# A change to a kernel

A Trainium2 kernel in Tile. Each change is traced through the code before it is run; then its result is given, and at the end why.

## The inputs

From the reference program:

~~~python
D_MODEL = 2048
BATCH = 1
SEQ = 512
DEPTH = 1
MIX_WIDTH = D_MODEL
ATTN_WIDTH = MIX_WIDTH // 2
SSM_WIDTH = MIX_WIDTH - ATTN_WIDTH
ATTN_HEAD_DIM = 128
ATTN_HEADS = ATTN_WIDTH // ATTN_HEAD_DIM
MOBA_BLOCK = 256
MOBA_TOPK = 3
Q_CHUNK = 32
SSM_HEAD_DIM = 64
SSM_HEADS = SSM_WIDTH // SSM_HEAD_DIM
SSM_GROUPS = 2
SSM_HEADS_PER_GROUP = SSM_HEADS // SSM_GROUPS
SSM_STATE = 128
SSM_CONV = 4
SSD_CHUNK = 128
XBC_WIDTH = SSM_WIDTH + 2 * SSM_GROUPS * SSM_STATE
IN_COLS = 3 * ATTN_WIDTH + SSM_WIDTH + XBC_WIDTH + SSM_HEADS
SPLIT_POINTS = (ATTN_WIDTH, 2 * ATTN_WIDTH, 3 * ATTN_WIDTH,
                3 * ATTN_WIDTH + SSM_WIDTH, 3 * ATTN_WIDTH + SSM_WIDTH + XBC_WIDTH)
D_FF = 5632
FFN_CONV = 3
EPS = 1e-6
kernel_name = "hymba_moba_ssd_convglu"
_drawn_inputs = setup_inputs
def setup_inputs(seed: int = 0) -> dict:
    key = jax.random.key(seed)
    ks = jax.random.split(key, 17)
    def nrm(k, shape, scale):
        return jax.random.normal(k, shape, jnp.float32) * scale
    x = nrm(ks[0], (BATCH, SEQ, D_MODEL), 1.0)
    norm1_w = 1.0 + nrm(ks[1], (DEPTH, D_MODEL), 0.02)
    w_in = nrm(ks[2], (DEPTH, D_MODEL, IN_COLS), D_MODEL ** -0.5)
    q_norm_w = 1.0 + nrm(ks[3], (DEPTH, ATTN_HEAD_DIM), 0.02)
    k_norm_w = 1.0 + nrm(ks[4], (DEPTH, ATTN_HEAD_DIM), 0.02)
    ssm_conv_w = nrm(ks[5], (DEPTH, SSM_CONV, XBC_WIDTH), SSM_CONV ** -0.5)
    ssm_conv_b = nrm(ks[6], (DEPTH, XBC_WIDTH), 0.02)
    dt0 = jnp.exp(jax.random.uniform(ks[7], (DEPTH, SSM_HEADS), jnp.float32,
                                     minval=math.log(1e-3), maxval=math.log(1e-1)))
    dt_bias = dt0 + jnp.log(-jnp.expm1(-dt0))
    a_log = jnp.log(jax.random.uniform(ks[8], (DEPTH, SSM_HEADS), jnp.float32, minval=1.0, maxval=16.0))
    d_skip = 1.0 + nrm(ks[9], (DEPTH, SSM_HEADS), 0.1)
    ssm_norm_w = 1.0 + nrm(ks[10], (DEPTH, SSM_WIDTH), 0.02)
    w_out = nrm(ks[11], (DEPTH, MIX_WIDTH, D_MODEL), MIX_WIDTH ** -0.5)
    norm2_w = 1.0 + nrm(ks[12], (DEPTH, D_MODEL), 0.02)
    w_up = nrm(ks[13], (DEPTH, D_MODEL, 2 * D_FF), D_MODEL ** -0.5)
    ffn_conv_w = nrm(ks[14], (DEPTH, FFN_CONV, 2 * D_FF), FFN_CONV ** -0.5)
    ffn_conv_b = nrm(ks[15], (DEPTH, 2 * D_FF), 0.02)
    w_down = nrm(ks[16], (DEPTH, D_FF, D_MODEL), D_FF ** -0.5)
    return {"x": x, "norm1_w": norm1_w, "w_in": w_in, "q_norm_w": q_norm_w, "k_norm_w": k_norm_w,
            "ssm_conv_w": ssm_conv_w, "ssm_conv_b": ssm_conv_b, "dt_bias": dt_bias, "a_log": a_log,
            "d_skip": d_skip, "ssm_norm_w": ssm_norm_w, "w_out": w_out, "norm2_w": norm2_w,
            "w_up": w_up, "ffn_conv_w": ffn_conv_w, "ffn_conv_b": ffn_conv_b, "w_down": w_down}
def setup_inputs(seed=0):
    import zlib
    import numpy as np
    out = dict(_drawn_inputs(seed))
    spreads = {}
    factors = {'norm1_w': 2.95,
     'q_norm_w': 8.0,
     'k_norm_w': 8.0,
     'ssm_conv_b': 3.015,
     'ssm_norm_w': 4.67,
     'norm2_w': 4.558,
     'ffn_conv_b': 4.542,
     'd_skip': 24.324}
    for name, (base, spread) in spreads.items():
        noise = np.random.default_rng([zlib.crc32(name.encode()), seed]).standard_normal(out[name].shape)
        drawn = base * np.exp(spread * noise) if base else spread * noise
        out[name] = __import__('jax').numpy.asarray(drawn.astype(out[name].dtype))
    for name, factor in factors.items():
        out[name] = (out[name] * factor).astype(out[name].dtype)
    return out
~~~

## The kernel

This version passes the check below. Parts that the changes do not touch are left out, as marked.

~~~python
import math
from contextlib import ExitStack
import concourse.bass as bass
import concourse.tile as tile
from concourse import mybir
from concourse._compat import with_exitstack
import concourse._compat as _compat
def _warn_once_fixed(msg, *args, **kwargs):
    kwargs.pop("level", None)
    pass
_compat.warn_once_per_call_stack = _warn_once_fixed
_compat.log.warn_once_per_call_stack = _warn_once_fixed
try:
    import concourse.bass as _b
    _b.log.warn_once_per_call_stack = _warn_once_fixed
except Exception:
    pass
F32 = mybir.dt.float32
F32R = mybir.dt.float32r
BF = mybir.dt.bfloat16
AF = mybir.ActivationFunctionType
OP = mybir.AluOpType
AX = mybir.AxisListType
D = 2048
S = 512
NK = D // 128
DH = 128
NH = 8
FF = 5632
NF = FF // 128
EPS = 1e-6
W_OFF, X_OFF, F_OFF = 20, 36, 4
HALF = 288
NEG = -1e30
_PC, _n = {}, 0
for _name, _w in (("nw1", 16), ("nw2", 16), ("sw", 8), ("qw", 1), ("kw", 1), ("dtb", 16),
                  ("alog", 16), ("dskip", 16), ("scw", 48), ("scb", 12)):
    _PC[_name] = _n
    _n += _w
NPC = _n
_PC["fcw"], _PC["fcb"], NPF = 0, 264, 352
OT = [x for j in range(8) for x in (j, j + 8)]
PASSES = [(0, 7), (7, 8), (15, 7)]
KT1, KT3, K11, KT2, K21, K22, KT4 = range(7)
PLACE = [4, 5, 0, 6, 2, 3, 7]
KIND = {"P5": KT1, "P7": KT3, "P1": K11, "P6": KT2, "P2": K21, "P3": K22, "P4": KT4}
def plan():
    L = []
    def fm(c0):
        L.extend(("fm", c0, h) for h in range(2))
    XB = 4096
    L.extend(("wide", XB, k) for k in range(0, NK, 2))
    fm(XB + 1024), fm(XB + 1280)
    L.extend(("z0", h, k) for h in range(2) for k in range(0, NK, 2))
    def pair(p):
        h = 2 * p
        fm(h * DH), fm(1024 + h * DH), fm(h * DH + DH)
        L.extend(("v", p, k) for k in range(0, NK, 4))
        fm(1024 + h * DH + DH)
    pair(0), pair(1)
    for i in range(4):
        fm(XB + 512 + i * 128)
    fm(XB + 1024 + 128), fm(XB + 1280 + 128)
    L.extend(("wide", 3072 + 512, k) for k in range(0, NK, 2))
    pair(2), pair(3)
    return L
OK_ORDER = list(range(8, 16)) + list(range(8))
def layout(x, norm1_w, w_in, q_norm_w, k_norm_w, ssm_conv_w, ssm_conv_b, dt_bias, a_log,
           d_skip, ssm_norm_w, w_out, norm2_w, w_up, ffn_conv_w, ffn_conv_b, w_down):
    import numpy as np
    c = np.ascontiguousarray
    xT = c(x[0].T.reshape(NK, 128, S))
    W = w_in[0].reshape(NK, 128, -1)
    def pack(blk):
        return blk.transpose(1, 0, 2).reshape(128, -1)
    wi, wz = [], []
    for kind, a, k in plan():
        if kind == "fm":
            wi.append(pack(W[k * 8:k * 8 + 8, :, a:a + 128]))
        elif kind == "wide":
            wi.append(pack(W[k:k + 2, :, a:a + 512]))
        elif kind == "v":
            wi.append(pack(W[k:k + 4, :, 2048 + a * 256:2048 + a * 256 + 256]))
        else:
            blk = W[k:k + 2]
            if a == 0:
                blk = np.concatenate([blk[:, :, 3072:3072 + 248], blk[:, :, 5632:5648]], axis=2)
            else:
                blk = blk[:, :, 3072 + 248:3072 + 512]
            wz.append(pack(blk))
    wi, wz = c(np.stack(wi)), c(np.stack(wz))
    Wo = w_out[0].reshape(NK, 128, NK, 128)
    first = [np.concatenate([Wo[OK_ORDER[k:k + 2], :, t] for t in OT[:4]], axis=2) for k in range(0, NK, 2)]
    wo = c(np.stack([pack(f) for f in first]
                    + [pack(Wo[OK_ORDER[k:k + 8], :, t]) for t in OT[4:] for k in (0, 8)]))
    Wu = w_up[0].reshape(2, 8, 128, 2, FF // 128, 128)
    wu = c(Wu.transpose(4, 3, 0, 2, 1, 5).reshape(-1, 128, 1024))
    Wd = w_down[0].reshape(NF // 2, 2, 128, NK // 2, 2, 128)
# ... lines 99 to 101 left out
    def put(name, arr, pp=pp):
        pp[:, _PC[name]:_PC[name] + arr.shape[1]] = arr
    put("nw1", norm1_w[0].reshape(16, 128).T)
    put("nw2", norm2_w[0].reshape(16, 128).T)
    put("sw", ssm_norm_w[0].reshape(8, 128).T)
    put("qw", q_norm_w[0][:, None])
    put("kw", k_norm_w[0][:, None])
    for n, a in (("dtb", dt_bias), ("alog", a_log), ("dskip", d_skip)):
        put(n, np.broadcast_to(a[0][None], (128, 16)))
    put("scw", ssm_conv_w[0].reshape(4, 12, 128).transpose(2, 1, 0).reshape(128, 48))
    put("scb", ssm_conv_b[0].reshape(12, 128).T)
    put("fcw", ffn_conv_w[0].reshape(3, 88, 128).transpose(2, 1, 0).reshape(128, 264), pf)
    put("fcb", ffn_conv_b[0].reshape(88, 128).T, pf)
    return {"xT": xT, "wi": wi, "wz": wz, "wo": wo, "wu": wu, **{"wd%d" % p: c(w) for p, w in enumerate(wds)}, "pp": pp, "pf": pf}
class Paced:
    def __init__(self, eng, key, clk):
        self.eng, self.key, self.clk = eng, key, clk
    def cost(self, name, out, args):
        n = 1
        for d in out.shape[1:]:
            n *= d
        if self.key == "pe":
            if name == "transpose":
                return 0.11
            return (max(n * 1.7, 200) if args[0].dtype == F32 else max(n * 0.42, 55)) / 1000
        if self.key == "act":
            return 0.2 + 0.84 * n / 1000
        if self.key == "pool":
            return 0.5 + 0.17 * n
        if name in ("tensor_scalar", "tensor_copy"):
# ... lines 132 to 135 left out
    def __getattr__(self, name):
        fn = getattr(self.eng, name)
        def call(out, *args, **kw):
            c = self.clk
            t = c[self.key]
            if c["last"][0] != self.key and self.key != "pe":
                t = max(t, c["last"][1])
            c[self.key] = t + self.cost(name, out, args)
            c["last"] = (self.key, c[self.key])
            return fn(out, *args, **kw)
        return call
@with_exitstack
def body(ctx, tc, xT, wi, wz, wo, wu, wd0, wd1, wd2, pp, pf, outT, dbg={}):
    nc = tc.nc
    clk = {"pe": 0.0, "act": 0.0, "dve": 0.0, "pool": 0.0, "last": ("pe", 0.0)}
    V, A_, T, G = (Paced(e, k, clk) for e, k in
                   ((nc.vector, "dve"), (nc.scalar, "act"), (nc.tensor, "pe"), (nc.gpsimd, "pool")))
    consts = ctx.enter_context(tc.tile_pool(name="consts", bufs=1))
    pstack = ExitStack()
    psum = pstack.enter_context(tc.tile_pool(name="psum", bufs=4, space=bass.MemoryType.PSUM))
    dram = ctx.enter_context(tc.tile_pool(name="scratch", bufs=1, space=bass.MemoryType.DRAM))
    ab, cw, work = ExitStack(), ExitStack(), ExitStack()
    wpool = ab.enter_context(tc.tile_pool(name="w", bufs=3))
    abp = ab.enter_context(tc.tile_pool(name="ab", bufs=1))
    cpool = cw.enter_context(tc.tile_pool(name="c", bufs=1, side="right"))
    wk = work.enter_context(tc.tile_pool(name="work", bufs=1, side="right"))
    ctx.enter_context(tc.manual_schedule())
    def acc_tile():
        return psum.tile([128, 512], F32, name="acc", bufs=5)
    def sm_tile():
        return psum.tile([128, 512], F32, name="sm", bufs=3)
    RW = 1024
    BEHIND = 2.5
    pieces = []
    raw_q = []
    state = {"dma": 0, "split": 0}
    def add_chunk(src, width, cuts, uses):
        ci = len(raw_q)
        raw_q.append((src, width))
        o = 0
        for w, u in zip(cuts, uses):
            pieces.append((ci, o, w, u))
            o += w
    raws, his, ready = {}, {}, {}
    def issue_dma(upto):
        while state["dma"] <= min(upto, len(raw_q) - 1):
            ci = state["dma"]
            src, width = raw_q[ci]
            r = wpool.tile([128, RW], F32, name="raw")
            if ci == 0:
                nc.sync.dma_start(r[:, :512], src[:, :512])
                nc.sync.dma_start(r[:, 512:width], src[:, 512:])
            else:
                nc.sync.dma_start(r[:, :width], src)
            raws[ci] = r
            state["dma"] += 1
    def issue_split(upto):
        while state["split"] <= min(upto, len(pieces) - 1):
# ... lines 194 to 196 left out
            h, l = (wpool.tile([128, 640], F32R, name=n)[:, W_OFF:] for n in ("hi", "lo"))
# ... lines 198 to 208 left out
    def dump(n, ap):
        if n in dbg:
            nc.sync.dma_start(dbg[n], ap)
    A, B = ([abp.tile([128, S + 64], F32R, name="%s%d" % (n, k))[:, X_OFF:X_OFF + S] for k in range(NK)]
            for n in "AB")
    C = [cpool.tile([128, S], F32, name=f"C{k}") for k in range(NK)]
    par = consts.tile([128, NPC], F32, name="par")
    identf = consts.tile([128, 128], F32, name="identf")
    identb = consts.tile([128, 128], BF, name="identb")
    tri = consts.tile([128, 128], F32, name="tri")
    ones = consts.tile([128, 128], F32, name="ones")
    maskb = consts.tile([128, 256], BF, name="maskb")
    rbc = consts.tile([128, S], F32, name="rbc")
    rstd = consts.tile([128, 4], F32, name="rstd")
    epsms = consts.tile([128, 4], F32, name="epsms")
    nhalf = consts.tile([128, 8], F32, name="nhalf")
    ebase = consts.tile([128, 1], F32, name="ebase")
    ea_log = consts.tile([128, 16], F32, name="ea_log")
    def pc(name, i=0, n=1):
        o = _PC[name] + i
        return (p2["par"] if name[0] == "f" else par)[:, o:o + n]
    def make_consts():
# ... lines 231 to 235 left out
        G.affine_select(tri, tri, pattern=[[1, 128]], base=0, channel_multiplier=-1,
                        compare_op=OP.is_ge, fill=0.0)
        G.affine_select(identf, identf, pattern=[[1, 128]], base=0, channel_multiplier=-1,
                        compare_op=OP.is_equal, fill=0.0)
# ... lines 240 to 242 left out
        V.memset(maskb[:, 128:], NEG)
    def stat_mm(ssq, p=None):
        p = sm_tile() if p is None else p
        for t in range(4):
            T.matmul(p[:, t:t + 1], ssq[:, t * 128:(t + 1) * 128], ones[:, 0:1], start=True, stop=True)
        V.tensor_scalar(rstd, p[:, 0:4], 1.0 / D, EPS, op0=OP.mult, op1=OP.add)
    def stat_bc(p=None):
        p = sm_tile() if p is None else p
        for t in range(4):
            T.transpose(p[:, t * 128:(t + 1) * 128], rstd[:, t:t + 1].to_broadcast([128, 128]), identf)
        A_.activation(rbc, p, AF.Copy)
    def g_norm1(ssq):
        yield
        stat_mm(ssq)
        V.tensor_scalar(epsms, rstd, EPS, None, op0=OP.mult)
        G.tensor_tensor(rstd, rstd, nhalf[:, 0:4], op=OP.pow)
        G.tensor_tensor(ea_log, ebase.to_broadcast([128, 16]), pc("alog", 0, 16), op=OP.pow)
        yield
        stat_bc()
        st["n1"] = True
    def tmp():
        return wk.tile([128, 516], F32, name="t", bufs=5)
    u_t = wk.tile([128, 516], F32, name="u")
    st = {}
    gens = []
    def spawn(g, urgent=False):
        step([g, 0.0, urgent, 0])
    def step(e):
# ... lines 271 to 286 left out
        elif say == "later":
            e[2] = False
    def advance(force=False):
        for e in list(gens):
            e[3] += 1
            ready_ = clk["pe"] >= e[1]
            if force or (e[2] and (ready_ or e[3] > 1)) or \
                    (ready_ and max(clk["act"], clk["dve"]) < clk["pe"] + BEHIND):
                step(e)
    locks = set()
    def lock(n):
        while n in locks:
            yield
        locks.add(n)
    def ssm_group(g):
        return dict(xs=wk.tile([128, 4, 512], F32, name="xs"),
                    Bf=wk.tile([128, S], F32, name="Bf"), Bt=wk.tile([128, 4, 128], F32, name="Bt"),
                    Cf=wk.tile([128, S], F32, name="Cf"), sz=wk.tile([128, 4, 512], F32, name="sz"))
    def g_conv(acc, ci, sg, kind, fi):
        V.tensor_tensor(u_t[:, 3:515], acc, rbc, op=OP.mult)
        t = tmp()
# ... lines 308 to 326 left out
    dtr = wk.tile([128, 4, 16], F32, name="dtr")
    loga = wk.tile([128, 4, 16], F32, name="loga")
    def g_dt():
# ... lines 330 to 332 left out
        xde = wk.tile([128, 512], F32, name="xde")
        na, e, s, s2, q = (xde[:, i * 64:(i + 1) * 64] for i in range(5))
        V.scalar_tensor_tensor(na, d, -1.0, d, op0=OP.mult, op1=OP.min)
        G.tensor_tensor(e, ebase.to_broadcast([128, 64]), na, op=OP.pow)
        for _ in range(4):
            yield
        V.tensor_scalar(s, e, 2.0, None, op0=OP.add)
        V.reciprocal(s, s)
        V.tensor_tensor(s, e, s, op=OP.mult)
        V.tensor_tensor(s2, s, s, op=OP.mult)
# ... lines 343 to 345 left out
        V.scalar_tensor_tensor(q, q, 1.0, s, op0=OP.add, op1=OP.mult)
        V.tensor_scalar(d, d, 0.0, None, op0=OP.max)
        V.scalar_tensor_tensor(d, q, 2.0, d, op0=OP.mult, op1=OP.add)
# ... lines 349 to 351 left out
    def g_ssm(g, sg):
        while "dt" not in st or "sz%d" % g not in st:
            yield
        hs = slice(g * 8, g * 8 + 8)
        acs = wk.tile([128, 4, 8], F32, name="acs")
        ex = wk.tile([128, 3, 4, 8], F32, name="ex")
        la = wk.tile([128, 4, 8], F32, name="la")
        V.tensor_copy(la, loga[:, :, hs])
        yield
        p = sm_tile()
        for i, m in enumerate((tri, ones)):
            T.matmul(p[:, i * 32:(i + 1) * 32], m, la.rearrange("p a b -> p (a b)"), start=True, stop=True)
        fl = lambda i: ex[:, i].rearrange("p a b -> p (a b)")
        V.tensor_copy(acs.rearrange("p a b -> p (a b)"), p[:, :32])
        V.tensor_copy(fl(2), p[:, 32:64])
        V.tensor_copy(fl(0), p[:, :32])
        V.tensor_tensor(fl(1), fl(2), fl(0), op=OP.subtract)
        A_.activation(ex, ex, AF.Exp)
        h = wk.tile([128, 512], F32, name="h")
        yield
        pr = sm_tile()
        T.transpose(pr[:32, :128], acs.rearrange("p a b -> p (a b)"), identf)
        row = wk.tile([32, 128], F32, name="row")
        V.tensor_copy(row, pr[:32, :128])
        drow = dram.tile([4, 8, 128], F32, name="drow%d" % g)
        nc.sync.dma_start(drow.rearrange("a b c -> (a b) c"), row)
        pb = sm_tile()
        for c in range(4):
            cs = slice(c * 128, (c + 1) * 128)
            T.matmul(pb[:, cs], sg["Bf"][:, cs], sg["Cf"][:, cs], start=True, stop=True)
        cbm = sg["Bf"].rearrange("p (a b) -> p a b", a=4)
        V.tensor_tensor(cbm, pb.rearrange("p (a b) -> p a b", a=4), tri[:, None, :].to_broadcast([128, 4, 128]),
                        op=OP.mult)
        bc = lambda x: x[:, :, None].to_broadcast([128, 8, 64])
        hv = lambda x: x.rearrange("p (a b) -> p a b", a=8)
        for c in range(4):
            cs = slice(c * 128, (c + 1) * 128)
            E = [wk.tile([128, 4, 128], F32, name="E", bufs=2) for _ in range(2)]
            for i in range(2):
                nc.sync.dma_start(E[i], drow[c:c + 1, 4 * i:4 * i + 4, :].to_broadcast([128, 4, 128]))
            yield
            yield
            for hh in range(8):
                V.tensor_scalar(E[hh // 4][:, hh % 4, :], E[hh // 4][:, hh % 4, :],
                                acs[:, c, hh:hh + 1], 0.0, op0=OP.subtract, op1=OP.min)
            for i in range(2):
                A_.activation(E[i], E[i], AF.Exp)
            yield
            xdt = wk.tile([128, 512], F32, name="xdt")
            xde = wk.tile([128, 512], F32, name="xde")
            V.tensor_tensor(hv(xdt), hv(sg["xs"][:, c, :]), bc(dtr[:, c, hs]), op=OP.mult)
            for i in range(2):
                V.tensor_tensor(E[i], E[i], cbm[:, c:c + 1, :].to_broadcast([128, 4, 128]), op=OP.mult)
            if c < 3:
                V.tensor_tensor(hv(xde), hv(xdt), bc(ex[:, 1, c, :]), op=OP.mult)
            yield
            yield
            pd = sm_tile()
            for hh in range(8):
                T.matmul(pd[:, hh * 64:(hh + 1) * 64], E[hh // 4][:, hh % 4, :],
                         xdt[:, hh * 64:(hh + 1) * 64], start=True, stop=True)
            y = wk.tile([128, 512], F32, name="y")
            V.tensor_tensor(hv(y), hv(sg["xs"][:, c, :]), bc(pc("dskip", g * 8, 8)), op=OP.mult)
            V.tensor_tensor(y, y, pd, op=OP.add)
            if c > 0:
                po = sm_tile()
                T.matmul(po, sg["Cf"][:, cs], h, start=True, stop=True)
                t = tmp()[:, :S]
                V.tensor_tensor(hv(t), hv(po), bc(ex[:, 0, c, :]), op=OP.mult)
                V.tensor_tensor(y, y, t, op=OP.add)
            if c < 3:
                ps = sm_tile()
                T.matmul(ps, sg["Bt"][:, c, :], xde, start=True, stop=True)
                if c == 0:
                    A_.activation(h, ps, AF.Copy)
                else:
                    V.tensor_tensor(hv(h), hv(h), bc(ex[:, 2, c, :]), op=OP.mult)
                    V.tensor_tensor(h, h, ps, op=OP.add)
            yield
            V.tensor_tensor(y, y, sg["sz"][:, c, :], op=OP.mult)
            t = tmp()[:, :S]
            ss = wk.tile([128, 1], F32, name="ss", bufs=2)
            A_.activation(t, y, AF.Square, accum_out=ss)
            V.tensor_scalar(ss, ss, 1.0 / 512, EPS, op0=OP.mult, op1=OP.add)
            G.tensor_tensor(ss, ss, nhalf[:, 0:1], op=OP.pow)
            V.tensor_scalar(y, y, ss, None, op0=OP.mult)
            yield
            yield
            pt = sm_tile()
            for f in range(4):
                T.transpose(pt[:, f * 128:(f + 1) * 128], y[:, f * 128:(f + 1) * 128], identf)
            for f in range(4):
                i = g * 4 + f
                A_.activation(C[8 + i][:, cs], pt[:, f * 128:(f + 1) * 128], AF.Copy, scale=pc("sw", i))
        st["ssm%d" % g] = True
    def g_q(acc, hd):
        qh = wk.tile([128, S], F32R, name="qh", bufs=2)
        ql = wk.tile([128, S], F32R, name="ql", bufs=2)
        A_.activation(qh, acc, AF.Copy, scale=pc("qw"))
        V.scalar_tensor_tensor(ql, acc, pc("qw"), qh.bitcast(F32), op0=OP.mult, op1=OP.subtract)
        sq = tmp()[:, :S]
        A_.activation(sq, acc, AF.Square)
        hd["q"] = (qh, ql)
        yield "soon"
        scq = wk.tile([128, 4], F32, name="scq", bufs=3)
        p = sm_tile()
        for t in range(4):
            T.matmul(p[:, t:t + 1], sq[:, t * 128:(t + 1) * 128], ones[:, 0:1], start=True, stop=True)
        V.scalar_tensor_tensor(scq, p[:, 0:4], 1.0 / DH, epsms, op0=OP.mult, op1=OP.add)
        G.tensor_tensor(scq, scq, nhalf[:, 0:4], op=OP.pow)
        V.tensor_scalar(scq, scq, DH ** -0.5, None, op0=OP.mult)
        hd["scq"] = scq
    def g_head(acc, hd):
        kt = wk.tile([128, S], F32, name="kt")
        A_.activation(kt, acc, AF.Copy, scale=pc("kw"))
        sq = tmp()[:, :S]
        A_.activation(sq, acc, AF.Square)
        yield "soon"
        rk = wk.tile([128, 4], F32, name="rk", bufs=2)
        p = sm_tile()
        for t in range(4):
            T.matmul(p[:, t:t + 1], sq[:, t * 128:(t + 1) * 128], ones[:, 0:1], start=True, stop=True)
        V.scalar_tensor_tensor(rk, p[:, 0:4], 1.0 / DH, epsms, op0=OP.mult, op1=OP.add)
        G.tensor_tensor(rk, rk, nhalf[:, 0:4], op=OP.pow)
        yield "later"
        yield from lock("kh")
        p = sm_tile()
        for t in range(4):
            T.transpose(p[:, t * 128:(t + 1) * 128], rk[:, t:t + 1].to_broadcast([128, 128]), identf)
        kh = wk.tile([128, S], F32R, name="kh")
        kl = wk.tile([128, S], F32R, name="kl")
        V.tensor_tensor(kt, kt, p, op=OP.mult)
        A_.activation(kh, kt, AF.Copy)
        V.tensor_tensor(kl, kt, kh.bitcast(F32), op=OP.subtract)
        qh, ql = hd["q"]
        for half in range(2):
            yield
            w = 256 * (half + 1)
            nb_ = half + 1
            Pt = [wk.tile([128, 512], F32, name="P", bufs=2) for _ in range(nb_)]
            def pv(i):
                return Pt[i][:, :w] if half else Pt[0][:, i * 256:(i + 1) * 256]
            ps = [sm_tile() for _ in range(nb_)]
            def sv(i):
                return ps[i][:, :w] if half else ps[0][:, i * 256:(i + 1) * 256]
            mx = wk.tile([128, 2], F32, name="mx", bufs=2)
            sm = wk.tile([128, 2], F32, name="sum", bufs=2)
            nb = wk.tile([128, 2], F32, name="nb", bufs=2)
            for i in range(2):
                qs = slice((2 * half + i) * 128, (2 * half + i + 1) * 128)
                T.matmul(sv(i), qh[:, qs], kh[:, :w], start=True, stop=False)
                T.matmul(sv(i), qh[:, qs], kl[:, :w], start=False, stop=False)
                T.matmul(sv(i), ql[:, qs], kh[:, :w], start=False, stop=False)
                o = w - 256 + 128 * i
                T.matmul(sv(i)[:, o:], identb, maskb[:, :w - o], start=False, stop=True)
                if half:
                    V.reduce_max(mx[:, i:i + 1], sv(i), axis=AX.X)
            if not half:
                V.reduce_max(mx, ps[0].rearrange("p (a b) -> p a b", a=2), axis=AX.X)
            V.scalar_tensor_tensor(nb, mx, -1.0, hd["scq"][:, 2 * half:2 * half + 2], op0=OP.mult, op1=OP.mult)
            for i in range(2):
                t = 2 * half + i
                A_.activation(pv(i), sv(i), AF.Exp, bias=nb[:, i:i + 1], scale=hd["scq"][:, t:t + 1],
                              accum_out=sm[:, i:i + 1])
            V.reciprocal(sm, sm)
            for i in range(2):
                V.tensor_scalar(pv(i), pv(i), sm[:, i:i + 1], None, op0=OP.mult)
            if half:
                locks.discard("kh")
            yield
            yield from lock("PT")
            ph = wk.tile([128, 4, 256], F32R, name="PTh")
            pl = wk.tile([128, 4, 256], F32R, name="PTl")
            for b2 in range(nb_):
                p = sm_tile()
                for b in range(2):
                    for i in range(2):
                        T.transpose(p[:, b * 256 + i * 128:b * 256 + (i + 1) * 128],
                                    pv(i)[:, (2 * b2 + b) * 128:(2 * b2 + b + 1) * 128], identf)
                hv = ph[:, 2 * b2:2 * b2 + 2, :].rearrange("p a b -> p (a b)")
                A_.activation(hv, p, AF.Copy)
                V.tensor_tensor(pl[:, 2 * b2:2 * b2 + 2, :].rearrange("p a b -> p (a b)"), p,
                                hv.bitcast(F32), op=OP.subtract)
            yield
            while "v" not in hd["pair"]:
                yield
            vh, vl = hd["pair"]["v"]
            po = sm_tile()
            hc = slice((hd["i"] % 2) * 128, (hd["i"] % 2) * 128 + 128)
            nkb = 2 * nb_
            for b in range(nkb):
# ... lines 543 to 545 left out
            locks.discard("PT")
            A_.activation(C[hd["i"]][:, half * 256:(half + 1) * 256], po[:, :256], AF.Copy)
        st["head%d" % hd["i"]] = True
    def mm3(out, ah, al, bh, bl, first, last):
        T.matmul(out, ah, bh, start=first, stop=False)
        T.matmul(out, ah, bl, start=False, stop=False)
        T.matmul(out, al, bh, start=False, stop=last)
    def fm_uses(R, k0, nks, nk_tot, box, done):
        uses = []
        for nk in nks:
            def use(h, l, k0=k0, nk=nk):
                if k0 == 0:
                    box["acc"] = acc_tile()
                for kk in range(nk):
                    k = k0 + kk
                    rh, rl = R(k)
                    mm3(box["acc"], h[:, kk * 128:(kk + 1) * 128], l[:, kk * 128:(kk + 1) * 128], rh, rl,
                        k == 0, k == nk_tot - 1)
                if k0 + nk == nk_tot:
                    done(box["acc"])
            uses.append(use)
            k0 += nk
        return uses
    def wide_use(R, k, box, done, pre=None):
        def use(h, l):
            if pre is not None:
                pre(k)
            if k == 0:
                box["acc"] = [acc_tile() for _ in range(4)]
            rh, rl = R(k)
            for t in range(4):
                ts_ = slice(t * 128, (t + 1) * 128)
                mm3(box["acc"][t], h[:, ts_], l[:, ts_], rh, rl, k == 0, k == NK - 1)
                if k == NK - 1:
                    done(t, box["acc"][t])
        return use
    def tok_use(k0, nk, cols, box, done):
        pitch = HALF if cols == 264 else cols
        def use(h, l):
            if k0 == 0:
                box["acc"] = [acc_tile() for _ in range(4)]
            edge = k0 == 0 or k0 + nk == NK
            order = [(kk, t) for t in range(4) for kk in range(nk)] if edge else \
                    [(kk, t) for kk in range(nk) for t in range(4)]
            for kk, t in order:
                k = k0 + kk
                ts_ = slice(t * 128, (t + 1) * 128)
                cc = slice(kk * pitch, kk * pitch + cols)
                o = box["acc"][t][:, :cols]
                T.matmul(o, A[k][:, ts_], h[:, cc], start=k == 0, stop=False)
                T.matmul(o, A[k][:, ts_], l[:, cc], start=False, stop=False)
                T.matmul(o, B[k][:, ts_], h[:, cc], start=False, stop=k == NK - 1)
                if k == NK - 1:
                    done(t, box["acc"][t])
        return use
    XR = lambda k: (A[k], B[k])
    ssq_box = {}
    def load_x(k):
        t = tmp()[:, :S]
        nc.sync.dma_start(t, xT[k])
        ssq_box[k] = t
    def prep_x(k):
        t = ssq_box[k]
        A_.activation(A[k], t, AF.Copy, scale=pc("nw1", k))
        V.scalar_tensor_tensor(B[k], t, pc("nw1", k), A[k].bitcast(F32), op0=OP.mult, op1=OP.subtract)
    def sq_x(k):
        t = ssq_box.pop(k)
        if k == 0:
            ssq_box["s"] = wk.tile([128, S], F32, name="y")
            A_.activation(ssq_box["s"], t, AF.Square)
        else:
            A_.activation(t, t, AF.Square)
            V.tensor_tensor(ssq_box["s"], ssq_box["s"], t, op=OP.add)
    sgs = {}
    ii = [0, 0]
    def next_src(kind):
        j = 1 if kind == "z0" else 0
        src = (wz if j else wi)[ii[j]]
        ii[j] += 1
        return src
    def add_fm(done):
        box = {}
        for h in range(2):
            add_chunk(next_src("fm"), 1024, [512, 512], fm_uses(XR, 8 * h, [4, 4], NK, box, done))
    def conv_done(g, kind, ci, fi=0):
        def done(acc):
            if g not in sgs:
                sgs[g] = ssm_group(g)
            spawn(g_conv(acc, ci, sgs[g], kind, fi), True)
        return done
    def wide(done, srcs, R, pre=None, tok=False):
        box = {}
        for k in range(0, NK, 2):
            mk = (lambda kk: tok_use(kk, 1, 512, box, done)) if tok else \
                 (lambda kk: wide_use(R, kk, box, done, pre))
            add_chunk(srcs(k), 1024, [512, 512], [mk(k), mk(k + 1)])
    def first_pre(k):
        if k + 4 < NK:
            load_x(k + 4)
        if k + 3 < NK:
            prep_x(k + 3)
            sq_x(k + 3)
        if k == NK - 2:
            spawn(g_norm1(ssq_box["s"]), True)
    first_acc = {}
    def g_first():
        while "n1" not in st:
            yield
        for t in range(4):
            spawn(g_conv(first_acc[t], t, sgs[0], "xs", t), True)
            yield
            yield
    def done_first(t, acc):
        first_acc[t] = acc
        if t == 3:
            sgs[0] = ssm_group(0)
            spawn(g_first(), True)
    wide(done_first, lambda k: next_src("wide"), XR, pre=first_pre)
    add_fm(conv_done(0, "Bf", 8))
    add_fm(conv_done(0, "Cf", 10))
    def z0_done(half):
        def done(t, acc):
            sz = sgs[0]["sz"]
            if half == 0:
                V.scalar_tensor_tensor(dtr[:, t, :], acc[:, 248:264], rstd[:, t:t + 1], pc("dtb", 0, 16),
                                       op0=OP.mult, op1=OP.add)
                A_.activation(sz[:, t, 0:248], acc[:, 0:248], AF.Silu, scale=rstd[:, t:t + 1])
                if t == 3:
                    spawn(g_dt())
            else:
                A_.activation(sz[:, t, 248:512], acc[:, 0:264], AF.Silu, scale=rstd[:, t:t + 1])
                if t == 3:
                    st["sz0"] = True
                    spawn(g_ssm(0, sgs[0]))
        return done
    for half in range(2):
        box = {}
        for k in range(0, NK, 2):
            add_chunk(next_src("z0"), 528, [528], [tok_use(k, 2, 264, box, z0_done(half))])
    def add_pair(p):
        pr = {}
        hds = [{"i": 2 * p + i, "pair": pr} for i in range(2)]
        add_fm(lambda acc: spawn(g_q(acc, hds[0])))
        add_fm(lambda acc: spawn(g_head(acc, hds[0])))
        add_fm(lambda acc: spawn(g_q(acc, hds[1])))
        box, vb = {}, {}
        def v_done(t, acc):
            if t == 0:
                vb["v"] = (wk.tile([128, 4, 256], F32R, name="vh"), wk.tile([128, 4, 256], F32R, name="vl"))
            vh, vl = vb["v"]
            A_.activation(vh[:, t, :], acc[:, :256], AF.Copy, scale=rstd[:, t:t + 1])
            V.scalar_tensor_tensor(vl[:, t, :], acc[:, :256], rstd[:, t:t + 1], vh[:, t, :].bitcast(F32),
                                   op0=OP.mult, op1=OP.subtract)
            if t == 3:
                pr["v"] = vb["v"]
        for k in range(0, NK, 4):
            add_chunk(next_src("v"), 1024, [512, 512],
                      [tok_use(k, 2, 256, box, v_done), tok_use(k + 2, 2, 256, box, v_done)])
        add_fm(lambda acc: spawn(g_head(acc, hds[1])))
    add_pair(0)
    add_pair(1)
    for i in range(4):
        add_fm(conv_done(1, "xs", 4 + i, i))
    add_fm(conv_done(1, "Bf", 9))
    add_fm(conv_done(1, "Cf", 11))
    def z1_done(t, acc):
        A_.activation(sgs[1]["sz"][:, t, :], acc, AF.Silu, scale=rstd[:, t:t + 1])
        if t == 3:
            st["sz1"] = True
            spawn(g_ssm(1, sgs[1]))
    wide(z1_done, lambda k: next_src("wide"), XR, tok=True)
    add_pair(2)
    add_pair(3)
    def split_mix(i):
        k = OK_ORDER[i]
        name = "ssm%d" % ((k - 8) // 4) if k >= 8 else "head%d" % k
        while name not in st:
            advance(True)
        dump("mix%d" % k, C[k])
        A_.activation(A[i], C[k], AF.Copy)
        V.tensor_tensor(B[i], C[k], A[i].bitcast(F32), op=OP.subtract)
    p2 = {}
    def phase2():
        while gens:
            advance(True)
        work.close()
        cw.close()
        p2["cmb"] = ctx.enter_context(tc.tile_pool(name="cmb", bufs=1, side="right"))
        p2["kinds"] = [None] * 7
        for t in (KT1, KT3, K11, KT2, K21):
            p2["kinds"][t] = cmb_tile(t)
        p2["pool"] = work.enter_context(tc.tile_pool(name="work2", bufs=1, side="right"))
        p2["ssq"] = rbc
    def cmb_tile(t):
        pool = p2["cmb"] if t < K22 else p2["cmb2"]
        c = pool.tile([128, 4096 + 64], F32R, name="cmb%d" % t)[:, F_OFF:F_OFF + 4096]
        return c.rearrange("p (a b c) -> p a b c", a=2, b=8)
    x2d = [dram.tile([128, S], F32, name="x2d%d" % j) for j in range(NK)]
    xd = dram.tile([128, 8, 2, 256], F32, name="xd")
    xin = {}
    def load_xin(i):
        xin[i] = p2["pool"].tile([128, S], F32, name="xin", bufs=5)
        nc.sync.dma_start(xin[i], xT[OT[i]])
    def sums(E, g, part=None):
        if part != 1:
            E.tensor_tensor(g[:, 4:6, :], g[:, 1:4:2, :], g[:, 0:2, :], op=OP.subtract)
        if part != 0:
            E.tensor_tensor(g[:, 6, :], g[:, 3, :], g[:, 4, :], op=OP.subtract)
            E.tensor_tensor(g[:, 7, :], g[:, 2, :], g[:, 6, :], op=OP.subtract)
    def square(t, i):
        if i == 0:
            A_.activation(p2["ssq"], t, AF.Square)
        else:
            q = p2["pool"].tile([128, S], F32, name="sq")
            A_.activation(q, t, AF.Square)
            V.tensor_tensor(p2["ssq"], p2["ssq"], q, op=OP.add)
    def g_x2(acc, i):
        if "pool" not in p2:
            phase2()
            for n in range(4):
# ... lines 766 to 768 left out
        V.tensor_tensor(t, acc, t, op=OP.add)
        if i % 2 == 0:
            p2["g%d" % (i // 2)] = p2["pool"].tile([128, 8, 256], F32, name="gx", bufs=2)
# ... lines 772 to 774 left out
        o = 2 * (i % 2)
        A_.activation(g[:, o:o + 2, :].rearrange("p a b -> p (a b)"), t, AF.Copy, scale=pc("nw2", j))
        nc.sync.dma_start(x2d[j], t)
        if i + 4 < NK:
# ... lines 779 to 783 left out
        for n, ts in enumerate(((KT1, K11), (KT2, K21, KT3))):
            sums(V, g, n)
            for t in ts:
                o = p2["kinds"][t][:, :, i // 2, :]
                A_.activation(o[:, 0], g[:, PLACE[t], :], AF.Copy)
                V.tensor_tensor(o[:, 1], g[:, PLACE[t], :], o[:, 0].bitcast(F32), op=OP.subtract)
        nc.sync.dma_start(xd[:, i // 2], g[:, 3:8:4, :])
        square(t_, i)
    last_acc = []
    MR = lambda k: (A[k], B[k])
    out_start = len(pieces)
    wide(lambda t, acc: spawn(g_x2(acc, t)), lambda k: wo[k // 2], MR)
    for i in range(4, NK):
        box = {}
        for h in range(2):
            add_chunk(wo[8 + (i - 4) * 2 + h], 1024, [512, 512],
                      fm_uses(MR, 8 * h, [4, 4], NK, box, lambda acc, i=i: spawn(g_x2(acc, i)) if i < NK - 1 else last_acc.append(acc)))
    load_x(0)
# ... lines 802 to 807 left out
    warm = psum.tile([128, 512], F32, name="acc", bufs=5)
# ... lines 809 to 835 left out
    lp = ctx.enter_context(tc.tile_pool(name="w2", bufs=1, reuse_waits="tile"))
    p2["par"] = lp.tile([128, NPF], F32, name="par2")
    sy.dma_start(p2["par"], pf)
    def side_tile(pool, shape, name, bufs=1):
        return pool.tile([128] + shape, F32, name=name, bufs=bufs)
# ... lines 841 to 843 left out
        groups.append(dict(ph="up", i=i, n=8, kinds=up_kinds,
                           src={"11": wu[4 * i], "12": wu[4 * i + 1], "21": wu[4 * i + 2], "22": wu[4 * i + 3]}))
# ... lines 846 to 852 left out
    def put(gi, *names):
        for x in names:
            if 0 <= gi < len(groups):
                pos[gi, x] = len(items)
                items.append((gi, x))
# ... lines 858 to 860 left out
    raw, chain, parts = {}, {}, {}
    cols = lambda gi: groups[gi]["n"] * 128
    def load(gi, name):
        if name == "21":
            r = lp.tile([128, 1024], F32, name="rawb", bufs=2)
        else:
            r = lp.tile([128, 1024], F32, name="rawa", bufs=4)
        sy.dma_start(r[:, :cols(gi)], groups[gi]["src"][name[:2]])
        raw[gi, name] = r
    def add(gi, name):
# ... lines 871 to 875 left out
        if name == "s1":
            if gi == 0:
                chain[gi] = lp.tile([128, 1024], F32, name="acc_s", bufs=2)
            else:
                chain[gi] = box["ps"].tile([128, 1024], F32, name="s", bufs=2)
# ... lines 881 to 887 left out
    SOURCE = {"P1": "11", "P2": "12", "P4": "22b", "P7": "21"}
    def split(k):
        if k >= len(items):
            return
        gi, x = items[k]
        n = cols(gi)
        src = raw[gi, SOURCE[x]] if x in SOURCE else chain[gi]
        h = lp.tile([128, 1024 + 64], F32R, name="hi2", bufs=3)[:, F_OFF:F_OFF + 1024]
        se.activation(h[:, :n], src[:, :n], AF.Copy)
        parts[k] = (h, src)
    def split_lo(k):
        if k >= len(items):
            return
        n = cols(items[k][0])
        h, src = parts[k]
        l = lp.tile([128, 1024 + 64], F32R, name="lo2", bufs=2)[:, F_OFF:F_OFF + 1024]
        ve.tensor_tensor(l[:, :n], src[:, :n], h[:, :n].bitcast(F32), op=OP.subtract)
        parts[k] = (h, l)
    events, after = {}, {}
    def at(slot, fn, *args, where=events):
        where.setdefault(slot, []).append(lambda: fn(*args))
# ... lines 909 to 919 left out
    gd = [dram.tile([128, n, 8, 256], F32, name="gd%d" % p) for p, (f, n) in enumerate(PASSES)]
    lds = []
    b_list = []
    def b_load(k):
        if k >= len(b_list):
            return
        p, t, h = b_list[k]
        m = PASSES[p][1] - 4 if h else 4
        if k < 2:
            ld = side_tile(lp, [4, 256], "acc_s", 2)
        else:
            ld = side_tile(box["pool"], [4, 256], "ld", box["depth"])
        sy.dma_start(ld[:, :m, :], gd[p][:, 4 * h:4 * h + m, PLACE[t], :])
        lds.append(ld)
    def b_split(k):
        p, t, h = b_list[k]
        ph = [g for g in groups if g["ph"] == "down" and g["p"] == p][0]["kinds"]
        m = PASSES[p][1] - 4 if h else 4
        if h == 0:
            ph[t] = cmb_tile(t)
        ld = lds.pop(0)
        hi, lo = (ph[t][:, x, 4 * h:4 * h + m, :] for x in range(2))
        se.activation(hi, ld[:, :m, :], AF.Copy)
        ve.tensor_tensor(lo, ld[:, :m, :], hi.bitcast(F32), op=OP.subtract)
    def down_pool():
        up_stack.close()
        box["pool"] = ctx.enter_context(tc.tile_pool(name="down", bufs=1, side="right", reuse_waits="tile"))
        box["depth"] = 5
# ... lines 948 to 950 left out
        slots = [2, 4, 5, 7, 8, 9, 9, 10, 11, 11, 12, 13, 14, 15]
# ... lines 952 to 961 left out
    def x_load(n):
        if n < 4:
            x_ld.append(side_tile(box["pool"], [4, 256], "ld", 3))
            sy.dma_start(x_ld[n], xd[:, 4 * (n % 2):4 * (n % 2) + 4, n // 2, :])
    def x_split(n):
        t, h = (K22, KT4)[n // 2], n % 2
        if h == 0:
            up_kinds[t] = cmb_tile(t)
        o = up_kinds[t][:, :, 4 * h:4 * h + 4, :]
        se.activation(o[:, 0], x_ld[n], AF.Copy)
        ve.tensor_tensor(o[:, 1], x_ld[n], o[:, 0].bitcast(F32), op=OP.subtract)
        x_load(n + 3)
    for n, slot in enumerate((2, 4, 5, 6)):
        at(slot, x_split, n)
    box = {}
    pds = [[dram.tile([128, 2, S], F32, name="pd%d_%d" % (p, m)) for m in range(8)] for p in range(2)]
    def down_after(g, x):
        X, a = g["X"], g["acc"]
        lo, hi = slice(0, 256), slice(256, 512)
        src, row, half, op = {"P1": (X[:, lo], 0, lo, OP.add), "P6": (X[:, lo], 0, hi, OP.add),
                              "P7": (X[:, lo], 1, hi, OP.add), "P4": (X[:, lo], 1, lo, OP.add),
                              "P5": (X[:, hi], 1, hi, OP.add), "P3": (X[:, hi], 0, hi, OP.add),
                              "P2": (g.get("Y"), 0, lo, OP.add)}[x]
# ... lines 985 to 996 left out
        X, i = g["X"], g["i"]
# ... lines 998 to 1013 left out
        def conv(u, ci, name, n):
            if n == 0:
                tt[name] = side_tile(pool, [S], name)
                se.activation(tt[name], u[:, 2:514], AF.Identity, bias=pc("fcb", ci), scale=pc("fcw", ci * 3 + 2))
            ve.scalar_tensor_tensor(tt[name], u[:, n:n + S], pc("fcw", ci * 3 + n), tt[name],
                                    op0=OP.mult, op1=OP.add)
        def val0():
            conv(uv, NF + i, "tv", 0)
            se.activation(tt["tg"], tt["tg"], AF.Silu)
        def last():
            if i % 2 == 0:
                box["gt"] = side_tile(pool, [8, 256], "gt")
            o = 2 * (i % 2)
            ve.tensor_tensor(box["gt"][:, o:o + 2, :].rearrange("p a b -> p (a b)"), tt["tg"], tt["tv"], op=OP.mult)
        def t_sums(n):
            sums(ve, box["gt"], n)
            if n:
                pr = i // 2
                p = max(q for q in range(3) if PASSES[q][0] <= pr)
                at(t0 + (11 if i < NF - 1 else 9), sy.dma_start, gd[p][:, pr - PASSES[p][0]], box["gt"])
# ... lines 1034 to 1041 left out
    def down_acc(gi):
        g = groups[gi]
        m, p = g["m"], g["p"]
        if gi < NF + 2:
            a = g["acc"] = side_tile(lp, [2, S], "acc_s", 2)
        else:
            a = g["acc"] = side_tile(box["pool"], [2, S], "acc", 4)
        if p == 0:
            for j in range(2):
                sy.dma_start(a[:, j, :], x2d[2 * m + j])
        else:
            sy.dma_start(a, pds[p - 1][m])
# ... lines 1054 to 1059 left out
    def start_up():
        work.close()
        p2["cmb2"] = ctx.enter_context(tc.tile_pool(name="cmb2", bufs=1, side="right", reuse_waits="tile"))
        box["pool"] = up_stack.enter_context(tc.tile_pool(name="up", bufs=1, side="right", reuse_waits="tile"))
        box["depth"] = 3
        for n in ("ug0", "uv0", "ug1", "uv1"):
            box[n] = box["pool"].tile([128, 516], F32, name=n)
            ve.memset(box[n][:, 0:2], 0.0)
        x_load(0), x_load(1), x_load(2)
    at(2, lambda: stat_mm(p2["ssq"], box["ps"].tile([128, 512], F32, name="y")))
    at(3, lambda: G.tensor_tensor(rstd, rstd, nhalf[:, 0:4], op=OP.pow))
    at(4, lambda: stat_bc(box["ps"].tile([128, 512], F32, name="y")))
    def run(slot, where=events):
        for fn in where.pop(slot, ()):
            fn()
    def step_slot(slot):
        run(slot)
        if slot > -2:
            split_lo(slot + 2)
        run(slot, after)
        split(slot + 3)
    for slot in range(min(events), -3):
# ... lines 1082 to 1088 left out
    box["ps"] = ctx.enter_context(tc.tile_pool(name="psum2", bufs=2, space=bass.MemoryType.PSUM,
                                               reuse_waits="tile"))
    step_slot(-2), step_slot(-1)
    for k, (gi, x) in enumerate(items):
        g = groups[gi]
        if x == "P5":
            g["X"] = box["ps"].tile([128, 512], F32, name="x")
        if x == "P2":
            g["Y"] = box["ps"].tile([128, 512], F32, name="y")
# ... lines 1098 to 1114 left out
    for slot in sorted(events):
        run(slot)
_DRAM = ["xT", "wi", "wz", "wo", "wu", "wd0", "wd1", "wd2", "pp", "pf"]
def kernel(**inputs):
# ... lines 1119 to 1124 left out
    args = [nc.dram_tensor(n, arrays[n].shape, mybir.dt.from_np(arrays[n].dtype), kind="ExternalInput").ap()
            for n in _DRAM]
    args.append(nc.dram_tensor("outT", (NK, 128, S), F32, kind="ExternalOutput").ap())
# ... lines 1128 to 1133 left out
~~~

## The check

Each version is built for the chip and then run in the instruction-level simulator with its race detector on. The run must end, and the outputs must be finite and agree with the reference within bounds. A version can fail by a data race, a semaphore race, a deadlock, NaN or inf, wrong values, a read of memory that it has not written, or a refusal by the build. The simulator fills memory that was never written with NaN and refuses most reads of bytes that still belong to an earlier tile. Tile gives a tile its slot at its first write; tiles of one tag take their slots in the order in which the code first writes them, while other ready work may be reordered; a deadlock over slots is found when the kernel is built.

## Change 1, to the kernel above

~~~diff
--- before.py
+++ after.py
@@ -53,10 +53,8 @@
     fm(XB + 1024), fm(XB + 1280)
     L.extend(("z0", h, k) for h in range(2) for k in range(0, NK, 2))
     def pair(p):
-        h = 2 * p
-        fm(h * DH), fm(1024 + h * DH), fm(h * DH + DH)
-        L.extend(("v", p, k) for k in range(0, NK, 4))
-        fm(1024 + h * DH + DH)
+        for c0 in (1024, 0, 2048):
+            L.extend(("tok", c0 + 256 * p, k) for k in range(0, NK, 4))
     pair(0), pair(1)
     for i in range(4):
         fm(XB + 512 + i * 128)
@@ -79,8 +77,8 @@
             wi.append(pack(W[k * 8:k * 8 + 8, :, a:a + 128]))
         elif kind == "wide":
             wi.append(pack(W[k:k + 2, :, a:a + 512]))
-        elif kind == "v":
-            wi.append(pack(W[k:k + 4, :, 2048 + a * 256:2048 + a * 256 + 256]))
+        elif kind == "tok":
+            wi.append(pack(W[k:k + 4, :, a:a + 256]))
         else:
             blk = W[k:k + 2]
             if a == 0:
@@ -444,46 +442,43 @@
                 i = g * 4 + f
                 A_.activation(C[8 + i][:, cs], pt[:, f * 128:(f + 1) * 128], AF.Copy, scale=pc("sw", i))
         st["ssm%d" % g] = True
-    def g_q(acc, hd):
-        qh = wk.tile([128, S], F32R, name="qh", bufs=2)
-        ql = wk.tile([128, S], F32R, name="ql", bufs=2)
-        A_.activation(qh, acc, AF.Copy, scale=pc("qw"))
-        V.scalar_tensor_tensor(ql, acc, pc("qw"), qh.bitcast(F32), op0=OP.mult, op1=OP.subtract)
-        sq = tmp()[:, :S]
-        A_.activation(sq, acc, AF.Square)
-        hd["q"] = (qh, ql)
-        yield "soon"
-        scq = wk.tile([128, 4], F32, name="scq", bufs=3)
-        p = sm_tile()
-        for t in range(4):
-            T.matmul(p[:, t:t + 1], sq[:, t * 128:(t + 1) * 128], ones[:, 0:1], start=True, stop=True)
-        V.scalar_tensor_tensor(scq, p[:, 0:4], 1.0 / DH, epsms, op0=OP.mult, op1=OP.add)
-        G.tensor_tensor(scq, scq, nhalf[:, 0:4], op=OP.pow)
-        V.tensor_scalar(scq, scq, DH ** -0.5, None, op0=OP.mult)
-        hd["scq"] = scq
-    def g_head(acc, hd):
-        kt = wk.tile([128, S], F32, name="kt")
-        A_.activation(kt, acc, AF.Copy, scale=pc("kw"))
-        sq = tmp()[:, :S]
-        A_.activation(sq, acc, AF.Square)
-        yield "soon"
-        rk = wk.tile([128, 4], F32, name="rk", bufs=2)
-        p = sm_tile()
-        for t in range(4):
-            T.matmul(p[:, t:t + 1], sq[:, t * 128:(t + 1) * 128], ones[:, 0:1], start=True, stop=True)
-        V.scalar_tensor_tensor(rk, p[:, 0:4], 1.0 / DH, epsms, op0=OP.mult, op1=OP.add)
-        G.tensor_tensor(rk, rk, nhalf[:, 0:4], op=OP.pow)
-        yield "later"
+    def g_norm_qk(tk, pr, key):
+        yield
+        ss = wk.tile([128, 4, 2], F32, name="ss8", bufs=2)
+        for i in range(2):
+            sq = tmp()[:, :S]
+            A_.activation(sq, tk[:, 2 * i:2 * i + 2, :].rearrange("p a b -> p (a b)"), AF.Square)
+            V.reduce_sum(ss[:, 2 * i:2 * i + 2, :].rearrange("p a b -> p (a b)"),
+                         sq.rearrange("p (a b) -> p a b", a=4), axis=AX.X)
+        V.scalar_tensor_tensor(ss, ss, 1.0 / DH, epsms[:, :, None].to_broadcast([128, 4, 2]),
+                               op0=OP.mult, op1=OP.add)
+        f8 = ss.rearrange("p a b -> p (a b)")
+        G.tensor_tensor(f8, f8, nhalf[:, 0:1].to_broadcast([128, 8]), op=OP.pow)
+        yield
+        h8 = tk.rearrange("p a (h d) -> p (a h) d", h=2)
+        V.tensor_tensor(h8, h8, f8[:, :, None].to_broadcast([128, 8, DH]), op=OP.mult)
+        pr[key] = tk
+    def g_head(hd):
+        pr = hd["pair"]
+        while "k" not in pr:
+            yield
         yield from lock("kh")
-        p = sm_tile()
-        for t in range(4):
-            T.transpose(p[:, t * 128:(t + 1) * 128], rk[:, t:t + 1].to_broadcast([128, 128]), identf)
-        kh = wk.tile([128, S], F32R, name="kh")
-        kl = wk.tile([128, S], F32R, name="kl")
-        V.tensor_tensor(kt, kt, p, op=OP.mult)
-        A_.activation(kh, kt, AF.Copy)
-        V.tensor_tensor(kl, kt, kh.bitcast(F32), op=OP.subtract)
-        qh, ql = hd["q"]
+        hc_ = slice((hd["i"] % 2) * 128, (hd["i"] % 2) * 128 + 128)
+        parts_ = {}
+        for key, w in (("k", "kw"), ("q", "qw")):
+            while key not in pr:
+                yield
+            p = sm_tile()
+            for t in range(4):
+                T.transpose(p[:, t * 128:(t + 1) * 128], pr[key][:, t, hc_], identf)
+            xh = wk.tile([128, S], F32R, name=key + "h")
+            xl = wk.tile([128, S], F32R, name=key + "l")
+            A_.activation(xh, p, AF.Copy, scale=pc(w))
+            V.scalar_tensor_tensor(xl, p, pc(w), xh.bitcast(F32), op0=OP.mult, op1=OP.subtract)
+            parts_[key] = (xh, xl)
+            yield
+        kh, kl = parts_["k"]
+        qh, ql = parts_["q"]
         for half in range(2):
             yield
             w = 256 * (half + 1)
@@ -508,10 +503,9 @@
                     V.reduce_max(mx[:, i:i + 1], sv(i), axis=AX.X)
             if not half:
                 V.reduce_max(mx, ps[0].rearrange("p (a b) -> p a b", a=2), axis=AX.X)
-            V.scalar_tensor_tensor(nb, mx, -1.0, hd["scq"][:, 2 * half:2 * half + 2], op0=OP.mult, op1=OP.mult)
+            V.tensor_scalar(nb, mx, -DH ** -0.5, None, op0=OP.mult)
             for i in range(2):
-                t = 2 * half + i
-                A_.activation(pv(i), sv(i), AF.Exp, bias=nb[:, i:i + 1], scale=hd["scq"][:, t:t + 1],
+                A_.activation(pv(i), sv(i), AF.Exp, bias=nb[:, i:i + 1], scale=DH ** -0.5,
                               accum_out=sm[:, i:i + 1])
             V.reciprocal(sm, sm)
             for i in range(2):
@@ -685,10 +679,19 @@
     def add_pair(p):
         pr = {}
         hds = [{"i": 2 * p + i, "pair": pr} for i in range(2)]
-        add_fm(lambda acc: spawn(g_q(acc, hds[0])))
-        add_fm(lambda acc: spawn(g_head(acc, hds[0])))
-        add_fm(lambda acc: spawn(g_q(acc, hds[1])))
-        box, vb = {}, {}
+        def evict(key):
+            box = {}
+            def done(t, acc):
+                if t == 0:
+                    box["tk"] = wk.tile([128, 4, 256], F32, name="tk", bufs=2)
+                A_.activation(box["tk"][:, t, :], acc[:, :256], AF.Copy)
+                if t == 3:
+                    spawn(g_norm_qk(box["tk"], pr, key), True)
+                    if key == "q":
+                        for hd in hds:
+                            spawn(g_head(hd))
+            return done
+        vb = {}
         def v_done(t, acc):
             if t == 0:
                 vb["v"] = (wk.tile([128, 4, 256], F32R, name="vh"), wk.tile([128, 4, 256], F32R, name="vl"))
@@ -698,10 +701,11 @@
                                    op0=OP.mult, op1=OP.subtract)
             if t == 3:
                 pr["v"] = vb["v"]
-        for k in range(0, NK, 4):
-            add_chunk(next_src("v"), 1024, [512, 512],
-                      [tok_use(k, 2, 256, box, v_done), tok_use(k + 2, 2, 256, box, v_done)])
-        add_fm(lambda acc: spawn(g_head(acc, hds[1])))
+        for done in (evict("k"), evict("q"), v_done):
+            box = {}
+            for k in range(0, NK, 4):
+                add_chunk(next_src("tok"), 1024, [512, 512],
+                          [tok_use(k, 2, 256, box, done), tok_use(k + 2, 2, 256, box, done)])
     add_pair(0)
     add_pair(1)
     for i in range(4):
~~~

### Trace

1. The hunks, in order.
 - `plan()`: each pair becomes three groups of `("tok", c0 + 256 * p, k)`, with c0 = 1024, 0, 2048.
 - `layout`: kind "v" becomes "tok", packing `W[k:k + 4, :, a:a + 256]`.
 - `g_q` and the front of `g_head` go. `g_norm_qk` is new: tag "ss8" (bufs 2), `tmp()`, a pow on G. `g_head(hd)` takes lock "kh" and builds kh, kl, qh, ql (bufs 1) through "sm" banks.
 - Softmax: constant scale `DH ** -0.5`.
 - `add_pair`: `evict` writes tag "tk" [128,4,256], bufs 2; three `tok_use` groups replace four `add_fm` and one v group.

2. Weight order. Pair 0 planned: k columns 1024..1279, q 0..255, v 2048..2303, four chunks each. The consumer runs `for done in (evict("k"), evict("q"), v_done)` with `next_src("tok")` four times each, in the same order. For p=3, k starts at 1792 and ends at 2048, the end of the k columns. Chunks per pair: before 4·2+4 = 12, now 12, so `ii[0]` stays aligned for the later fm and wide chunks. Pieces per pair: 24 before, 24 now. Each row is 4·256 = 1024 wide, so `np.stack` stays uniform. `next_src` gives j=0 for "tok", hence `wi`. Agreed on both sides.

3. Closures. Does a loop variable bind late? `box` and `done` are passed as arguments to `tok_use`; `key` and the inner `box` belong to each `evict` call. `pc(w)` is evaluated before `half` rebinds `w`. All values are the intended ones.

4. Accumulators. `tok_use` takes four "acc" tiles of five banks. The first use (k0=0) walks t outermost, so q's t=0 takes the fifth bank and t=1 waits for k's t=0 to be evicted by `A_.activation(box["tk"][:, t, :], acc[:, :256], AF.Copy)`. That eviction was issued in k's last use, before any q matmul. 5 + 3 "sm" = 8 banks, unchanged. The two z0 halves already follow each other this way, and each later eviction precedes its successor in the code.

5. Normalisation values. For i=0, `tk[:, 0:2, :]` flattens to (t,h,d) = 512; viewed with a=4 it gives t0h0, t0h1, t1h0, t1h1, matching `ss[:, 0:2, :]`. For i=1, t=2 and 3. Then ss = sum/128 + epsms[t]. `g_norm1` makes epsms while rstd still holds ms+EPS, so epsms = EPS·(ms+EPS), the correct epsilon for rows not multiplied by rstd. The pow by nhalf has the same use as in the removed code. `h8` merges a (step 256) and h (step 128) into eight runs of 128, in the order of f8. The in-place multiply is elementwise. Is epsms written before it is read? Its write is in `g_norm1`, whose `st["n1"]` gates `g_first`; pairs follow the z0 chunks. The old heads read it at the same stage.

6. Head build. `pr[key][:, t, hc_]` is [128 tokens,128 dims]; its transpose lands at `p[:, t*128:...]`, one 2 KiB bank in all. `xh` = p·w, rounded into F32R; `xl` = p·w − xh. qw and kw are per dim, which is now the partition, so the [128,1] scale is right. VectorE reads one tensor from PSUM (p), the other from SBUF, as the Trainium skill's PSUM page requires (at most one PSUM tensor input). Scores carry both norms; bias is −mx/√128 and scale 1/√128, equal to the old scq on normalised q. Masking is untouched.

7. Legality of the other operands. The pow on G reads only SBUF: ss8 and a broadcast nhalf. `reduce_sum` takes SBUF fp32 to fp32 along the free axis. Transposes are fp32 against identf into fp32 PSUM. `-DH ** -0.5` parses as −(128^−0.5). `cost` gets `out` positionally everywhere; part of it is left out, and its visible use is out.shape and args[0]. Nothing here breaks a stated rule.

8. Single-buffered qh, ql. Could the second head overwrite them too early? The last readers are the score matmuls of both halves, all before `if half: locks.discard("kh")`, and the next writer is behind `yield from lock("kh")`. The lock covers them.

9. Lock cycle? A head holding "kh" may wait for "q" in pr, or hold "PT" and wait for "v". Heads spawn only at q's t=3; `g_norm_qk` takes no lock, and v_done comes from the main stream. No lock is awaited by a producer.

10. "tk", bufs 2: pair 0 k in slot 0, pair 0 q in slot 1, pair 1 k in slot 0 again. Is its first ACT write issued before pair 0 head 1 has issued its k transposes? That would be a slot wait on later code. Between q done and that write lie v (8 pieces) and k's first 7 pieces, about 24·0.1075 = 2.6 us modelled each.
 - During v, head 0 takes the k transposes at spawn, then q, half top, scores, PT transposes, then waits for v: about four steps in eight pieces.
 - After v: one step for po, one for half 1 scores and the discard, then head 1 takes the lock and transposes k in that step. That is three steps, two advances at best, against about seven pieces.
 - Competing work is `g_ssm(0)`, whose DVE load per chunk is around 10 us over some eight steps; the gate `clk["pe"] + BEHIND` should not starve heads for seven pieces.
 - Slot 1 gets a further eight pieces. Pair 2 to 3 repeats this with `g_ssm(1)`; pair 1 to 2 has six fm groups and a wide group between.
 `step` and the advance calls are partly left out, so the margin is an estimate; the printed lines give at least twice the needed steps.

11. vh and vl, bufs 1. Pair 1's v write comes about 24 pieces after pair 0's v. Head 1 needs about nine steps after head 0's release (k, q, half top, scores, PT, po, and the second half). This fits.

12. P, bufs 2. Head 0 half 1 uses both slots; head 1 allocates P three steps after getting "kh". Head 0 stands earlier in `gens` and its next step transposes both P tiles, with PT not yet contended. Earlier in order.

13. `tmp` in `g_norm_qk`: sq is written and reduced in one step, so no slot outlives a yield there. Removed blocks held no explicit waits; "scq", "rk", "kt" and hd["q"] have no remaining printed reader.

14. Space. Removed: qh, ql one buffer each 4096, kt 2048, scq and rk 160 with 32-byte padding. Added: tk 8192, ss8 64. Net +1952 bytes. Printed tiles after the change: w 12288 + 15360, ab 73728, C 32768, consts 5152, work 86144 = 225440 bytes of 229376, leaving 3936; before, 223488. The previous total already exceeds 208 KiB, so the scratch carveout cannot be taken off in full here. Tiles in left-out lines of `g_conv` and `g_dt` cannot be counted, so a refusal is possible but not shown.

15. Weighing. Arithmetic, chunk order, locks and operand rules close. The riskiest access is pair 1's first write of "tk"; it closes through `if half: locks.discard("kh")` being reached well before pair 1's k group ends. Remaining doubts are slot pacing (deadlock) and SBUF space. The forecast is a pass.

Verdict before the run: it passes the check (chance of passing: 77 in 100).

### Result

The version deadlocked.

~~~text
DeadlockException: Deadlock detected!
Tile vh_6183 (needed by I-6185, InstActivation from kernel.py::143) is waiting for a slot of tag 'vh' (without tag= or offset=, a tile's tag is its name) of pool 'work' (bufs=1); all of that tag's slots are held by vh_5149.
Tile raw_6291 (needed by I-6292, InstDMACopy from kernel.py::187) is waiting for a slot of tag 'raw' (without tag= or offset=, a tile's tag is its name) of pool 'w' (bufs=3); all of that tag's slots are held by raw_6036, raw_6145, raw_6217.
Tile acc_6220 (needed by I-6226, InstMatmult from kernel.py::143) is waiting for a slot of tag 'acc' (without tag= or offset=, a tile's tag is its name) of pool 'psum' (bufs=5); all of that tag's slots are held by acc_5889, acc_5890, acc_5891, acc_5892, acc_6219.
If the tiles on a line above must be live at the same time, raise bufs= for their tag or give some of them another tag.
  line 1132, in kernel: with _tile.TileContext(nc) as tc:
~~~

## Trying a fix

`vh_6183` needs the only `vh` slot, held by `vh_5149`. A full `raw` tag and `acc_6220`, behind the four undrained accumulators `acc_5889` to `acc_5892`, follow from that. Adjacent `acc_6219` and `acc_6220` show a four-tile group next, which rules out pair 1's v, followed by fm groups; this is likely pair 3's v, followed by `wo`. `v_done` writes `vh` in the main stream, while the older pair's heads read it only in their `po` step, issued when `advance` chooses. The change spawns both heads together after q and serialises their k and q builds behind "kh"; nothing makes them finish within 24 pieces, as step 11 assumed. A second buffer adds 8192 bytes for `vh` and `vl`, against 3936 left by step 14. The repair must issue the old reads before the write, as `split_mix` does. `tk` has the same unguarded reuse, so it gets the same guard.

~~~diff
--- before.py
+++ after.py
@@ -472,4 +472,5 @@
             for t in range(4):
                 T.transpose(p[:, t * 128:(t + 1) * 128], pr[key][:, t, hc_], identf)
+            st["%s%d" % (key, hd["i"])] = True
             xh = wk.tile([128, S], F32R, name=key + "h")
             xl = wk.tile([128, S], F32R, name=key + "l")
@@ -680,8 +681,12 @@
         pr = {}
         hds = [{"i": 2 * p + i, "pair": pr} for i in range(2)]
+        def settle(name):
+            while p and any("%s%d" % (name, 2 * p - n) not in st for n in (1, 2)):
+                advance(True)
         def evict(key):
             box = {}
             def done(t, acc):
                 if t == 0:
+                    settle(key)
                     box["tk"] = wk.tile([128, 4, 256], F32, name="tk", bufs=2)
                 A_.activation(box["tk"][:, t, :], acc[:, :256], AF.Copy)
@@ -695,4 +700,5 @@
         def v_done(t, acc):
             if t == 0:
+                settle("head")
                 vb["v"] = (wk.tile([128, 4, 256], F32R, name="vh"), wk.tile([128, 4, 256], F32R, name="vl"))
             vh, vl = vb["v"]
~~~

Each guarded write now follows every read of the previous pair in program order. The old heads already have k, q and v, so forced steps can finish them, and no buffer is added. The new risk is order: forcing also steps the new pair's first head, which must not take "PT" before the old head's last half. It needs several steps after "kh", while the old head needs one. Left-out lines of `step` and later slot pacing remain unverified. A pass is expected. Chance of passing: 77 in 100.

The patched version passed the check.

The run confirms that the slot deadlock is gone; the patched version was not run on a chip. `settle("head")` cures the fault and keeps the change. `advance(True)` steps every generator, so pacing is given up at a guarded write wherever the older heads have not got far enough. No run tested `settle("head")` or the `tk` hunks alone. `sz` has one buffer, and `z1_done` writes it while nothing printed waits for `st["ssm0"]` before that write; a similar guard belongs there.

## Why change 1 failed

The check finds a deadlock over slots at build: where `tc.manual_schedule()` fixes every engine's order, a first write must not stand in the code ahead of the reads that would free its slot if those reads depend on work behind it on its engine. Before the change `vh` was just as unguarded. What protected it was pacing: its first head was spawned four pieces before the v group, and the heads happened to finish in time.

On a chip. The build stops while the instructions are being ordered, so no program exists and nothing reaches a chip.

The trace in hindsight. Step 11 went wrong: "Head 1 needs about nine steps" and "This fits" compared steps with 24 pieces, assuming that the head steps about every two or three pieces. It counted for pair 1's write only. It did not apply the gate `max(clk["act"], clk["dve"]) < clk["pe"] + BEHIND` while `g_ssm(1)`, two `g_norm_qk` and the other head compete. Parts of `step` and the main loop are left out, so the printed code does not show which of these loads delayed the heads. It also started at head 0's release, though head 0 must first wait for its own pair's v. `split_mix` shows the loop that was missing.

Step 9 checked locks but not the producer's wait for a slot. Step 10's `tk` estimate guarantees no order either; the message did not report `tk`, and the patched version no longer relies on the estimate. Step 15 ranked `tk` riskiest and named slot pacing only as a remaining doubt.

To carry over. When a change moves when paced generators are spawned, or alters their steps or load, check for every tile they read whose slot is used again that the code forces the last old reader out before the next first write; a count of steps against pieces is no guarantee.
